# A change to a kernel

A Trainium2 kernel in raw Bass. Each change is traced through the code before it is run; then its result is given, and at the end why.

## The inputs

From the reference program:

~~~python
D_MODEL = 1024
BATCH = 1
SEQ = 512
DEPTH = 1
CHUNK = 64
Q_BLOCK = 128
NORM_EPS = 1e-5
POOL_WIDTH = D_MODEL // 2
POOL_WINDOWS = (2, 4, 8, 16)
POOL_GROUPS = len(POOL_WINDOWS)
POOL_GROUP_DIM = POOL_WIDTH // POOL_GROUPS
DIFF_HEADS = 4
DIFF_HEAD_DIM = 64
DIFF_V_DIM = 2 * DIFF_HEAD_DIM
DIFF_WIDTH = DIFF_HEADS * DIFF_V_DIM
QK_WIDTH = DIFF_HEADS * 2 * DIFF_HEAD_DIM
MIX_WIDTH = POOL_WIDTH + DIFF_WIDTH
IN_WIDTH = POOL_WIDTH + 2 * QK_WIDTH + DIFF_WIDTH
ROT_DIM = DIFF_HEAD_DIM // 4
ROPE_THETA = 500000.0
MEM_LEN = 256
X_HEADS = 4
X_HEAD_DIM = D_MODEL // X_HEADS
N_EXPERTS = 32
TOP_K = 4
D_EXPERT = D_MODEL
SWIGLU_ALPHA = 1.702
SWIGLU_LIMIT = 7.0
EXPERT_BLOCK = 128
HEAD_DIM = 64
RWKV_HEADS = 12
RWKV_WIDTH = RWKV_HEADS * HEAD_DIM
DECAY_LORA = 64
ICLR_LORA = 64
GATE_LORA = 128
ATTN_GROUPS = ((128, 1), (512, 4), (2048, 16))
HEADS_PER_GROUP = 4
ATTN_HEADS = HEADS_PER_GROUP * len(ATTN_GROUPS)
ATTN_WIDTH = ATTN_HEADS * HEAD_DIM
ATTN_BLOCK = 128
def setup_inputs(seed=0):
    out = dict(first_inputs(seed))
    for name, value in second_inputs(seed + 1).items():
        if name != "x":
            out[name + "_2"] = value
    return out
def setup_inputs(seed=0):
    import zlib
    import numpy as np
    out = dict(_drawn_inputs(seed))
    spreads = {}
    factors = {'lambda_k2': 5.774,
     'xattn_norm_g': 8.0,
     'mem_norm_g': 6.171,
     'b_gu': 32.221,
     'b_down': 35.615,
     'g_post_mix_2': 3.784,
     'w2_2': 8.0,
     'lnx_w_2': 4.282,
     'lnx_b_2': 8.0,
     'g_pre_ffn_2': 2.891,
     'g_post_ffn_2': 3.934,
     'ffn_norm_g': 4.378,
     'b_router': 6.622}
    for name, (base, spread) in spreads.items():
        noise = np.random.default_rng([zlib.crc32(name.encode()), seed]).standard_normal(out[name].shape)
        drawn = base * np.exp(spread * noise) if base else spread * noise
        out[name] = __import__('jax').numpy.asarray(drawn.astype(out[name].dtype))
    for name, factor in factors.items():
        out[name] = (out[name] * factor).astype(out[name].dtype)
    return out
~~~

## The kernel

This version passes the check below. Parts that the changes do not touch are left out, as marked.

~~~python
import math
from contextlib import ExitStack, nullcontext
import concourse.bass as bass
from concourse import mybir
from concourse.alu_op_type import AluOpType as ALU
F32 = mybir.dt.float32
F32R = mybir.dt.float32r
BF16 = mybir.dt.bfloat16
I32 = mybir.dt.int32
U32 = mybir.dt.uint32
ACT = mybir.ActivationFunctionType
AX = mybir.AxisListType
P = 128
D = 1024
KD = D // P
S = 512
NT = S // P
MEM = 256
MT = MEM // P
EPS1 = 1e-5
# ... lines 21 to 23 left out
HD = 64
LAM_INIT = 0.2
XH = 4
XD = D // XH
# ... lines 28 to 31 left out
RT = RW // P
# ... lines 33 to 36 left out
SLOT = 2048
NSLOT = 6
UC = 256
# ... lines 40 to 47 left out
NCOLS = sum(n for _, n in COLS.values())
# ... lines 49 to 70 left out
        cols = src.shape[-1] * (src.shape[1] if len(src.shape) == 3 else 1)
        dst = self.buf[:, u % NSLOT, 0:cols]
        return dst.rearrange("p (q n) -> p q n", q=src.shape[1]) if len(src.shape) == 3 else dst
    def load(self, eng, n):
        upto = min(self.next_use + n + NSLOT - 1, self.hold)
        while self.next_load < upto:
            u = self.next_load
            if u >= NSLOT:
                eng.wait_ge(self.used, u - NSLOT + 1)
            eng.dma_start(self.slot(u, self.units[u]), self.units[u]).then_inc(self.landed[u % NSLOT], 16)
            self.next_load += 1
    def take(self, eng, k, cols=UC):
# ... lines 83 to 89 left out
class Machine:
    def __init__(self, nc, ctx, dram, units):
        self.nc, self.dram, self.ctx = nc, dram, ctx
        self.ring = Ring(nc, ctx, units)
        self.psum = ctx.enter_context(nc.psum_tensor("psum", [P, 8, 512], F32))
        self.ps = [self.psum[:, i, :] for i in range(8)]
        self.X = ctx.enter_context(nc.sbuf_tensor("X", [P, NT, D], F32))
        self.cols = ctx.enter_context(nc.sbuf_tensor("cols", [P, NCOLS], F32))
        self.ident = ctx.enter_context(nc.sbuf_tensor("ident", [P, P], F32))
        self.subln = ctx.enter_context(nc.sbuf_tensor("subln_scaled", [P, 1], F32))[:, :]
        self.waited = self.sem("pool_waited")
# ... lines 101 to 106 left out
    def sem(self, name):
        return self.ctx.enter_context(self.nc.semaphore(name))
# ... lines 109 to 113 left out
    def col(self, name, i=0, n=1):
        o, _ = COLS[name]
        return self.cols[:, o + i:o + i + n]
    def const(self, name, more=0):
        o, n = CONST[name]
        return self.dram["consts"][:, o:o + n + more]
    def row(self, name, part=P):
        o, n = ROWS[name]
        return self.dram["rows"][0:1, o:o + n].to_broadcast([part, n])
class Signal:
    def __init__(self, m, name):
        self.sem, self.base = m.named(name)
        self.m, self.name = m, name
    def at(self, n):
        return self.base + n
    def end(self, n):
# ... lines 130 to 147 stand in the diff
    tmp = st.enter_context(nc.sbuf_tensor(m.name("norm_stats"), [P, 4, nt], F32))
    squares, mean, root, scaled, turned, loaded, rowed, stored, whole, rounded = stage_signals(
        m, "norm_squares", "norm_mean", "norm_root", "norm_scaled", "norm_turned", "row_loaded",
# ... lines 151 to 156 left out
    with nc.Block() as block:
        @block.sync
        def _(sp):
            m.ring.load(sp, 0)
        @block.scalar
        def _(act):
            if row is not None:
                act.dma_start(rowb[:, :], row).then_inc(loaded.sem, 16)
            for t in range(nt):
                sink = xn if xn is not src else m.psum[:, 2 * t:2 * t + 2, :].rearrange("p a b -> p (a b)")
                sink = sink[:, t, :] if xn is not src else sink
                nc.scalar.activation(sink, src[:, t, :], ACT.Square,
                                     accum_out=tmp[:, 0, t:t + 1]).then_inc(squares.sem, 1)
# ... lines 170 to 241 left out
            def _(pe):
                for t in range(nt):
                    pe.wait_ge(final.sem, final.at(t + 1))
                    for k in range(KD):
                        last = nc.tensor.transpose(ps[k][:, t * P:(t + 1) * P], xn[:, t, k * P:(k + 1) * P], m.ident[:, :])
                        if t == nt - 1:
                            last.then_inc(turned.sem, 1)
# ... lines 249 to 257 left out
    def __init__(self, m, buffers, ahead=0, widths=None, places=None):
# ... lines 259 to 261 left out
        self.high, self.low = buffers
        self.rounded, self.ready = stage_signals(m, "weights_rounded", "weights_split")
    def parts_of(self, i):
        u, n = self.first + i, SLOT if self.widths is None else self.widths[i]
        high, low = self.places[i][0] if i in self.places else (self.high[:, i % 2, :], self.low[:, i % 2, :])
        return u, self.m.ring.buf[:, u % NSLOT, 0:n], high[:, 0:n], low[:, 0:n]
    def round(self, act, i):
        ring, (u, w, high, low) = self.m.ring, self.parts_of(i)
        act.wait_ge(ring.landed[u % NSLOT], 16 * (u // NSLOT + 1))
        before = self.places[i][1] if i in self.places else i - 2
        if before is not None and before >= 0:
            act.wait_ge(ring.used, self.first + before + 1)
        self.m.nc.scalar.copy(high, w).then_inc(self.rounded.sem, 1)
    def rest(self, dve, i):
        u, w, high, low = self.parts_of(i)
        dve.wait_ge(self.rounded.sem, self.rounded.at(i + 1))
        self.m.nc.vector.tensor_tensor(low, w, high.bitcast(F32), ALU.subtract).then_inc(self.ready.sem, 1)
    def head(self, dve):
        u, w, high, low = self.parts_of(0)
# ... lines 281 to 283 left out
    def take(self, pe, k, cols=UC):
        ring = self.m.ring
# ... lines 286 to 289 left out
        shape = lambda z: z[:, 0:k * cols].rearrange("p (k n) -> p k n", k=k)
        return tuple(shape(z) for z in self.parts_of(i)[2:4])
    def end(self, n):
        self.rounded.end(n), self.ready.end(n)
# ... lines 294 to 302 left out
def split_tiles(m, pe, w, x, ktiles, tiles, i, done, n=S, banks=8):
    for j in range(tiles):
        split_tile(m, w, x, ktiles, j, (i + j) % banks, n).then_inc(done.sem, 1)
def project_first(m, x, split, up, qk, v, y, tabs):
    nc, ps = m.nc, m.ps
    done, freed, loaded, angle, sines, roped, pooled, partner, pool_out, y_rounded = stage_signals(
        m, "tile_done", "tile_freed", "tables_loaded", "angle_step", "sines", "rot_done", "pooled", "partner_used", "pool_done",
        "y_rounded")
# ... lines 311 to 315 left out
    with nc.Block() as block:
        @block.sync
        def _(sp):
            m.ring.load(sp, 8)
# ... lines 320 to 377 left out
        def _(dve):
# ... lines 379 to 429 left out
            for g in range(4):
                V.scalar_tensor_tensor(y_low[:, g, :], ps[4 + g][:, :], m.col("pool_scale", g), y_high[:, g, :].bitcast(F32),
                                       ALU.mult, ALU.subtract)
# ... lines 433 to 460 stand in the diff
    sb = lambda name, shape: st.enter_context(nc.sbuf_tensor(name, shape, F32))
    mask, sc, a, aT = sb("mask_diff", [P, S]), sb("scores", [P, 2, 2, S]), sb("weights", [P, 2, S]), sb("weights_T", [P, 2, S])
    o, sq, stat, small = sb("o", [P, N, P]), sb("o_squares", [P, N, P]), sb("stats", [P, N, 2, 4]), sb("o_stats", [P, 4, N])
    y_high, y_low = y
    loaded, scored, maxed, expd, combined, turned, turned_out, made, out_copied, vs, os_, oturn, y_rounded, squared = stage_signals(
# ... lines 466 to 469 left out
        def _(sp):
            m.ring.load(sp, mod.UNITS)
# ... lines 472 to 594 left out
def add_projection(m, x, split, fetch=None):
    nc, ps = m.nc, m.ps
    done, freed, fetched = stage_signals(m, "tile_done", "tile_freed", "tokens_loaded")
    with nc.Block() as block:
        @block.sync
        def _(sp):
            m.ring.load(sp, 4)
            if fetch is not None:
                sp.dma_start(fetch[0][:, :, :], fetch[1].rearrange("(t p) d -> p t d", p=P)).then_inc(fetched.sem, 16)
                sp.wait_ge(fetched.sem, fetched.at(16))
        @block.tensor
        def _(pe):
            for u in range(4):
                w = split.take(pe, KD)
                for t in range(NT):
                    i = 4 * u + t
                    if i >= 8:
                        pe.wait_ge(freed.sem, freed.at(i - 7))
                    split_token_tile(m, w, x, KD, t, i % 8, t == 0).then_inc(done.sem, 1)
        @block.scalar
        def _(act):
            for u in range(1, 4):
                split.round(act, u)
        @block.vector
        def _(dve):
            for i in range(16):
                if i % 4 == 0 and i < 12:
                    split.rest(dve, i // 4 + 1)
                dve.wait_ge(done.sem, done.at(i + 1))
                z = m.X[:, i % 4, i // 4 * UC:(i // 4 + 1) * UC]
                nc.vector.tensor_tensor(z, ps[i % 8][:, 0:UC], z, ALU.add).then_inc(freed.sem, 1)
    split.end(4), done.end(16), freed.end(16), fetched.end(16 if fetch is not None else 0)
def memory_kv(m, x, split, kT, vm, biases):
    nc, ps = m.nc, m.ps
    done, freed = stage_signals(m, "tile_done", "tile_freed")
    with nc.Block() as block:
        @block.sync
        def _(sp):
            m.ring.load(sp, 8)
        @block.tensor
        def _(pe):
            for u in range(8):
                w = split.take(pe, KD)
                if u >= 4:
                    pe.wait_ge(freed.sem, freed.at(2 * u - 6))
                if u < 4:
                    split_tiles(m, pe, w, x, KD, 2, 2 * u, done, n=MEM)
                    continue
                for t in range(MT):
                    split_token_tile(m, w, x, KD, t, (2 * u + t) % 8, t == 0).then_inc(done.sem, 1)
        @block.gpsimd
        def _(pool):
            biases.split(pool)
        @block.scalar
        def _(act):
            biases.load(act)
            for i in range(16):
                if i % 2 == 0 and i < 14:
                    split.round(act, i // 2 + 1)
                act.wait_ge(done.sem, done.at(i + 1))
                dst = kT[:, i, :] if i < 8 else vm[:, i % 2, (i - 8) // 2 * UC:((i - 8) // 2 + 1) * UC]
                nc.scalar.copy(dst, ps[i % 8][:, 0:UC]).then_inc(freed.sem, 1)
        @block.vector
        def _(dve):
            for u in range(1, 8):
                split.rest(dve, u)
    split.end(8), done.end(16), freed.end(16)
def project_to(m, x, split, dst, tiles):
    nc, ps = m.nc, m.ps
    done, freed = stage_signals(m, "tile_done", "tile_freed")
    with nc.Block() as block:
        @block.sync
        def _(sp):
            m.ring.load(sp, tiles // 2)
        @block.tensor
        def _(pe):
            for u in range(tiles // 2):
                w = split.take(pe, KD)
                if u >= 4:
                    pe.wait_ge(freed.sem, freed.at(2 * u - 6))
                split_tiles(m, pe, w, x, KD, 2, 2 * u, done)
        @block.scalar
        def _(act):
            for i in range(tiles):
                if i % 2 == 0 and i < tiles - 2:
                    split.round(act, i // 2 + 1)
                act.wait_ge(done.sem, done.at(i + 1))
                nc.scalar.copy(dst[:, i, :], ps[i % 8][:, :]).then_inc(freed.sem, 1)
        @block.vector
        def _(dve):
            for u in range(1, tiles // 2):
                split.rest(dve, u)
    split.end(tiles // 2), done.end(tiles), freed.end(tiles)
def cross_attention(m, st, q, kT, vm, o, split):
    nc, ps = m.nc, m.ps
    N = XH * NT
    scale = XD ** -0.5
    sb = lambda name, shape: st.enter_context(nc.sbuf_tensor(name, shape, F32))
    p, pT, stat = sb("x_probs", [P, 4, MEM]), sb("x_probs_T", [P, 2, MT, S]), sb("x_stats", [P, N, 4])
    o_high, o_low = o
    scored, maxed, expd, combined, turned, turned_out, made, out_copied, vs, biased, o_rounded = stage_signals(
        m, "scored", "maxed", "exponentials", "combined", "turned", "turned_copied", "av_done", "av_copied", "soft_step",
        "exp_bias", "y_rounded")
    with nc.Block() as block:
        @block.sync
        def _(sp):
            m.ring.load(sp, 0)
# ... lines 702 to 759 left out
        def _(dve):
            V = nc.vector
            for i in range(N + 5):
# ... lines 763 to 775 left out
                if i >= NT + 4 and (i - 4) % NT == 0:
                    h = (i - 4) // NT - 1
                    for c in range(2):
                        dve.wait_ge(o_rounded.sem, o_rounded.at(2 * h + c + 1))
                        V.tensor_tensor(o_low[:, 2 * h + c, :], ps[6 + c][:, :], o_high[:, 2 * h + c, :].bitcast(F32),
                                        ALU.subtract).then_inc(out_copied.sem, 1)
    scored.end(N), maxed.end(N), expd.end(N), combined.end(N), turned.end(N), turned_out.end(2 * XH)
    made.end(2 * XH), out_copied.end(2 * XH), vs.end(N), biased.end(N), o_rounded.end(2 * XH)
class SplitBiases:
# ... lines 785 to 791 stand in the diff
            act.dma_start(full[E * i:E * i + E, :], m.dram["b_gu"]).then_inc(loaded.sem, 16)
    def split(self, pool):
        Q, full, bias, loaded, step = self.m.nc.gpsimd, self.full, self.bias, self.loaded, self.step
# ... lines 795 to 808 left out
def experts(m, st, lists, members, late, bias, eye, table, hidden):
    nc, ps, ring = m.nc, m.ps, m.ring
    sb = lambda name, shape, dt=F32: st.enter_context(nc.sbuf_tensor(name, shape, dt))
    x = sb("expert_x", [P, D])
    x_high, x_low, h_high, h_low = (sb(n, [P, KD, P], F32R) for n in ("expert_x_high", "expert_x_low", "expert_h_high", "expert_h_low"))
    high, low = sb("weights_high", [P, 4, SLOT], F32R), sb("weights_low", [P, 4, SLOT], F32R)
# ... lines 815 to 820 left out
        h_rounded, h_split, down_done, y_copied, y_stored, sel_g_ready, rounded, ready, onehot, listed = stage_signals(
            m, "index_ready", "x_gathered", "x_turned", "x_rounded", "x_ready", "gu_done", "gate_ready", "gu_freed", "sigmoid_done",
            "h_step", "h_ready", "h_turned", "h_rounded", "h_split", "down_done", "y_copied", "y_stored", "sel_gu_ready",
            "weights_rounded", "weights_split", "rank_onehot", "listed")
# ... lines 825 to 830 left out
    N = UE + DNN - U0
# ... lines 832 to 1073 left out
    nc, ps = m.nc, m.ps
    R0, R1 = CAP // P, S // P
    N = NT * TOPK
    at = lambda kb, name, shape, dt=F32: place.at(kb, f"exit_{name}", shape, dt)
    fetched = [at(32 + 4 * i if i < 15 else 128 + 4 * (i - 15), "fetched", [D]) for i in range(17)]
    xn = [fetched[4 * t if t else 16] for t in range(NT)]
# ... lines 1080 to 1082 left out
    rowb, stat = at(124, "norm_row", [D]), at(140, "norm_stats", [NT, 6])
# ... lines 1084 to 1098 left out
    added, weighed, squares, mean, root, scaled, turned, whole_made, rounded, over_added, diagonal, summed, cleared, dense_turned, dense_copied, shifted, over_tables = stage_signals(
        m, "experts_added", "row_weighed", "norm_squares", "norm_mean", "norm_root", "norm_scaled", "norm_turned",
        "norm_whole", "norm_rounded", "over_added", "gate_diagonal", "rows_summed", "over_cleared", "turned",
        "turned_copied", "shifted", "over_tables")
    landed = [Signal(m, f"fetched{i}") for i in range(N)]
    over_landed = [Signal(m, f"fetched_over{i}") for i in range(4)]
    rows, rows_over = (z.rearrange("e s d -> (e s) d") for z in (table, table_over))
# ... lines 1106 to 1367 left out
        sb = lambda name, shape: st.enter_context(m.nc.sbuf_tensor(m.name(name), shape, F32))
        self.silu_c, self.row, self.ones = sb("silu_c", [P, KD, 32]), sb("mod_row", [P, 2, UC]), sb("mod_ones", [P, 1])
        self.silu, self.made, self.copied, self.turned, self.step, self.cleared = stage_signals(
            m, "silu_done", "mod_made", "mod_copied", "mod_turned", "mod_step", "mod_cleared")
    UNITS = 3 * D // UC
# ... lines 1373 to 1375 left out
    def start(self, act):
        act.wait_ge(self.cleared.sem, self.cleared.at(1))
        self.m.nc.scalar.activation(self.silu_c[:, :, 0], self.m.col("c", 0, KD), ACT.Silu).then_inc(self.silu.sem, 1)
# ... lines 1379 to 1403 left out
        m, V, h = self.m, self.m.nc.vector, self.half
# ... lines 1405 to 1413 left out
def gate_row(m, columns, row):
    nc, ps = m.nc, m.ps
    done, = stage_signals(m, "tile_done")
    with nc.Block() as block:
        @block.sync
        def _(sp):
            m.ring.load(sp, 0)
        @block.tensor
        def _(pe):
            for k in range(KD):
                ins = nc.tensor.matmul(ps[k // 4][:, k % 4 * P:(k % 4 + 1) * P], columns[:, k:k + 1].to_broadcast([P, P]),
                                       m.ident[:, :], start=True, stop=True)
            ins.then_inc(done.sem, 1)
        @block.vector
        def _(dve):
# ... lines 1429 to 1445 stand in the diff
                if j == 0:
                    pe.wait_ge(loaded.sem, loaded.at(48))
                pe.wait_ge(freed.sem, freed.at(j + 1))
                if j >= 4:
                    pe.wait_ge(partner.sem, partner.at(j - 3))
# ... lines 1451 to 1469 left out
        def _(act):
            act.dma_start(rot[:, :], m.const("rot2")).then_inc(loaded.sem, 16)
            act.dma_start(cs[:, :], m.const("cos2")).then_inc(loaded.sem, 16)
            act.dma_start(sn[:, :], m.const("sin2")).then_inc(loaded.sem, 16)
            for i in range(n_qk + n_v):
                if i < n_qk and i % 2 == 0:
                    split.round(act, i // 2 + 1)
                elif i >= n_qk and (i - n_qk) % NT == 0 and i + NT < n_qk + n_v:
                    split.round(act, RT + (i - n_qk) // NT + 1)
                act.wait_ge(done.sem, done.at(i + 1))
                if i < n_qk:
                    nc.scalar.copy(qk[:, i, :], ps[i % 4][:, :]).then_inc(freed.sem, 1)
                else:
                    u, t = (i - n_qk) // NT, (i - n_qk) % NT
                    nc.scalar.copy(v[:, t, u * UC:(u + 1) * UC], ps[i % 4][:, 0:UC]).then_inc(freed.sem, 1)
        @block.vector
        def _(dve):
            V = nc.vector
            def rope(j):
                dve.wait_ge(roped.sem, roped.at(j + 1))
                V.tensor_tensor(t1[:, :], qk[:, j, :], cs[:, :], ALU.mult).then_inc(step.sem, 1)
                V.tensor_tensor(t2[:, :], ps[4 + j % 4][:, :], sn[:, :], ALU.mult).then_inc(partner.sem, 1)
                dve.wait_ge(step.sem, step.at(2 * j + 1))
                dve.wait_ge(partner.sem, partner.at(j + 1))
                V.tensor_tensor(qk[:, j, :], t1[:, :], t2[:, :], ALU.add).then_inc(step.sem, 1)
                dve.wait_ge(step.sem, step.at(2 * j + 2))
            split.rest(dve, 1)
            for t in range(NT):
                V.tensor_scalar(m.X[:, t, :], Z[:, t, :], rr[:, t, 0:1], None, ALU.mult)
            for u in range(2, 4):
                split.rest(dve, u)
            dve.wait_ge(loaded.sem, loaded.at(48))
            for u in range(4, 9):
                split.rest(dve, u)
                rope(2 * u - 8)
                rope(2 * u - 7)
# ... lines 1506 to 1524 stand in the diff
    def blocks(n):
        return [(g, k0 + b) for g, k0, nb, _ in groups(n) for b in range(nb)]
# ... lines 1527 to 1529 left out
    parts = [len(chunks(i % NT)) for i in range(N)]
    before = [sum(parts[:i]) for i in range(N + 1)]
# ... lines 1532 to 1540 stand in the diff
            def scores(i, b):
                u = 3 * i + b
                if u >= 2:
                    pe.wait_ge(masked.sem, masked.at(u - 1))
# ... lines 1545 to 1574 left out
            for i in range(N + 2):
                mod.products(pe, 2 * i)
                for b in range(3):
# ... lines 1578 to 1585 left out
                        outputs(i - 2)
                    if b == 1:
# ... lines 1588 to 1595 stand in the diff
                if i < N:
                    w = len(blocks(i % NT)) * P
                    act.wait_ge(maxed.sem, maxed.at(i + 1))
                    for h in range(2):
                        nc.scalar.activation(sc[:, i % 2, h, 0:w], sc[:, i % 2, h, 0:w], ACT.Exp, bias=stat[:, i, 0, h:h + 1],
# ... lines 1601 to 1608 stand in the diff
                        c = before[a] + k
                        if k == parts[a] // 2:
                            mod.copy(act, 2 * i + 1)
                        act.wait_ge(turned.sem, turned.at(c + 1))
                        nc.scalar.copy(pT[a % 2][h][:, q * P:(q + w) * P], ps[4 + c % 2][:, 0:w * P]).then_inc(turned_out.sem, 1)
                else:
                    mod.copy(act, 1)
            act.wait_ge(out_copied.sem, out_copied.at(N))
            act.dma_start(kept, oT[:, :, :].rearrange("p a s -> p (a s)")).then_inc(stored.sem, 16)
            act.wait_ge(stored.sem, stored.at(16))
        @block.vector
# ... lines 1620 to 1626 stand in the diff
                    if i >= 2:
                        dve.wait_ge(turned.sem, turned.at(before[i - 1]))
                    for b, (g, k0, nb, at) in enumerate(groups(n)):
                        u = 3 * i + b
                        dve.wait_ge(scored.sem, scored.at(u + 1))
# ... lines 1632 to 1645 left out
                if i >= 2:
                    a = i - 2
                    p, n = a // NT, a % NT
                    dve.wait_ge(made.sem, made.at(a + 1))
                    V.tensor_copy(oT[:, p, n * P:(n + 1) * P], ps[6][:, 0:P]).then_inc(out_copied.sem, 1)
# ... lines 1651 to 1658 stand in the diff
    raw, wa, sq = sb("shift_in", [P, 2, 1 + S]), sb("low_rank_in", [P, S]), sb("kk_squares", [P, S])
    bonus_out = sb("bonus_out", [P, S])
    w2a2, heads, reset = sb("w2a2", [P, RW]), sb("heads", [P, P]), sb("reset", [P, S])
    sw, cs, before, a, W, Winv, Wprev, t1 = [m.X[:, i // 2, i % 2 * S:(i % 2 + 1) * S] for i in range(8)]
    loaded, done, freed, low_rank, shifted, tanhed, rated, decayed, scanned, squared, rooted, raised, product, \
        summed, totalled, step, pair_done, stored = stage_signals(
            m, "tables_loaded", "tile_done", "tile_freed", "low_rank_done", "shifted", "tanh_done", "rates_done",
# ... lines 1666 to 1669 left out
    N = len(mu)
    with nc.Block() as block:
        @block.sync
        def _(sp):
            m.ring.load(sp, N // 2)
# ... lines 1675 to 1750 left out
        def _(dve):
            Z = nc.vector
# ... lines 1753 to 1814 left out
    nc, ps = m.nc, m.ps
    ring = m.ring.buf[:, :, :].rearrange("p a b -> p (a b)")
    x = m.X[:, :, :].rearrange("p t d -> p (t d)")
    first, ahead = m.ring.next_use % NSLOT * SLOT, 3
# ... lines 1819 to 1835 left out
    X, BK, XT = [carve(ring, "slots", H12, HD) for _ in range(3)]
# ... lines 1837 to 1841 left out
    tmp = carve(ring, "slots", RT, HD)
# ... lines 1843 to 1848 left out
    sb = lambda name, shape: st.enter_context(nc.sbuf_tensor(name, shape, F32))
    g2, bonus_in, stat = sb("g2", [P, RW]), sb("bonus", [P, RT, S]), sb("y_stats", [P, 5, H12])
# ... lines 1851 to 1916 left out
        def _(sp):
            sp.wait_ge(loaded.sem, loaded.at(160))
            sp.dma_start(g2[:, :], m.dram["g2"]).then_inc(spilled.sem, 16)
            sp.dma_start(bonus_in[:, :, :].rearrange("p j s -> p (j s)"), bonus).then_inc(spilled.sem, 16)
            sp.wait_ge(a_freed.sem, a_done("GT", NT - 1, 1))
            sp.wait_ge(d_freed.sem, d_done("XT", NT - 1, LV - 1, G - 1))
            m.ring.hold = m.ring.next_use + ahead
            m.ring.load(sp, 0)
# ... lines 1925 to 2327 left out
        def _(sp):
            m.ring.load(sp, 12)
            sp.wait_ge(loaded.sem, loaded.at(32))
# ... lines 2331 to 2396 left out
        def _(sp):
            m.ring.load(sp, KF)
        @block.tensor
        def _(pe):
            for i in range(KF):
                w = split.take(pe, KD)
                if i >= 4:
                    pe.wait_ge(freed.sem, freed.at(i - 3))
                split_tiles(m, pe, w, x, KD, 2, 2 * i, done)
        @block.scalar
        def _(act):
            for i in range(KF):
                if i + 1 < KF:
                    split.round(act, i + 1)
                act.wait_ge(done.sem, done.at(2 * i + 1))
                if i >= 2:
                    act.wait_ge(freed.sem, freed.at(i - 1))
                nc.scalar.activation(s[:, i % 2, :], ps[2 * i % 8][:, :], ACT.Silu).then_inc(silu.sem, 1)
        @block.vector
        def _(dve):
            for i in range(KF):
                if i + 1 < KF:
                    split.rest(dve, i + 1)
                dve.wait_ge(silu.sem, silu.at(i + 1))
                dve.wait_ge(done.sem, done.at(2 * i + 2))
                nc.vector.tensor_tensor(F[:, i, :], s[:, i % 2, :], ps[(2 * i + 1) % 8][:, :], ALU.mult).then_inc(freed.sem, 1)
# ... lines 2423 to 2431 left out
        def _(sp):
            m.ring.load(sp, N)
# ... lines 2434 to 2451 left out
        def _(act):
            for u in range(N):
                split.round(act, u)
                nc.scalar.copy(F_high[:, u % 2, :, :], F[:, 2 * u:2 * u + 2, :]).then_inc(rounded.sem, 1)
            for t in range(NT):
                act.wait_ge(done.sem, done.at(t + 1))
                nc.scalar.copy(z[:, t, 0:512], ps[2 * t][:, :])
        @block.vector
        def _(dve):
            for u in range(N):
                split.rest(dve, u)
                dve.wait_ge(rounded.sem, rounded.at(u + 1))
                nc.vector.tensor_tensor(F_low[:, u % 2, :, :], F[:, 2 * u:2 * u + 2, :],
                                        F_high[:, u % 2, :, :].bitcast(F32), ALU.subtract).then_inc(parted.sem, 1)
            for t in range(NT):
                dve.wait_ge(done.sem, done.at(t + 1))
                nc.vector.tensor_copy(z[:, t, 512:1024], ps[2 * t + 1][:, :])
# ... lines 2469 to 2481 left out
class Room:
    def __init__(self, m, st, name, kbytes, base=None):
        self.m, self.base = m, m.nc.sbuf_base if base is None else base
        if st is not None:
            st.enter_context(m.nc.sbuf_tensor(name, [P, kbytes * 256], F32))
    def at(self, kbytes, name, shape, dt=F32):
        return self.m.nc.alloc_sbuf_tensor_at(self.m.name(name), [P] + list(shape), dt, offset=self.base + int(kbytes * 1024))
    def pair(self, kbytes, name, n):
        return tuple(self.at(kbytes + 2 * n * i, f"{name}_{part}", [n, S], F32R) for i, part in enumerate(("high", "low")))
def weight_parts(m, st):
    return tuple(st.enter_context(m.nc.sbuf_tensor(m.name(n), [P, 2, SLOT], F32R)) for n in ("w_high", "w_low"))
# ... lines 2493 to 2505 left out
        def _(sp):
            m.ring.load(sp, 4)
# ... lines 2508 to 2618 left out
class Slots:
    def __init__(self, m, place, idf, oh, rank, tot, gates, slots, flag, dense):
# ... lines 2621 to 2627 stand in the diff
        def step_(ins):
            n[0] += 1
# ... lines 2630 to 2649 left out
def project_and_route(m, o, split, place, top, hidden):
    nc, ps = m.nc, m.ps
    eye, gates, members = top
    xn, hT = [place(4 * i, "xn", [D]) for i in range(2)], [place(8 + 4 * i, "hT", [KD, P]) for i in range(2)]
    row, sink, wr, br = place(16, "row", [D]), place(20, "sink", [2, 512], BF16), place(22, "w_router", [KD, E]), place(23, "b_router", [E])
# ... lines 2655 to 2658 left out
    cst, cstf, chosen = place(29, "triangle", [2, P], BF16), place(12, "triangle_f", [2, P]), place(29.5, "chosen", [NT, E], BF16)
    rank, v8, i8, idf = place(29.75, "ranks", [NT, E]), place(30.25, "top8", [NT, 8]), place(30.375, "top8_i", [NT, 8], U32), place(30.5, "top8_f", [NT, 8])
# ... lines 2661 to 2667 stand in the diff
    with nc.Block() as block:
        @block.sync
        def _(sp):
            sp.dma_start(cstf[:, :, :].rearrange("p a b -> p (a b)"), m.const("before", P)).then_inc(loaded.sem, 16)
            sp.dma_start(iota[:, :], m.const("iota")).then_inc(loaded.sem, 16)
# ... lines 2673 to 2840 left out
            step.end(n[0])
    split.end(4), done.end(4 * NT), loaded.end(LOADS), added.end(2 * NT), squares.end(2 * NT), mean.end(2 * NT), root.end(NT)
# ... lines 2843 to 2848 stand in the diff
    gu = lambda e: [dram["w_gu"][e, k * P:(k + 1) * P, :] for k in range(GUN)]
    down = lambda e: [dram["w_down"][e, k * 2 * P:(k + 1) * 2 * P, :].rearrange("(c p) n -> p c n", p=P) for k in range(DNN)]
# ... lines 2851 to 2860 left out
def program(nc, dram, upto=99):
    with ExitStack() as ctx:
        m = Machine(nc, ctx, dram, plan(dram))
        neglam = ctx.enter_context(nc.sbuf_tensor("neglam", [P, 1], F32))
        m.ring.hold = len(m.ring.units) - (KF // 2 + KF + 4 + 12)
# ... lines 2866 to 2872 stand in the diff
        moe = ctx.enter_context(ExitStack())
        bias = new(moe, "bias", [96, 2 * D], BF16)
# ... lines 2875 to 2877 left out
        with ExitStack() as st:
            y_room = Room(m, st, "y_room", 32)
            y = y_room.pair(0, "y", KD)
            qk, v = new(st, "qk", [P, 8, S]), new(st, "v", [P, NT, 512])
            with ExitStack() as st2:
                x = pair(st2, "hT", KD)
# ... lines 2884 to 2890 stand in the diff
                    rot_a, rot_b = (y_room.at(16 + 2 * i, n, [S]) for i, n in enumerate(("rot_a", "rot_b")))
                    tabs = (rot_a[:, :].bitcast(I32), rot_b, angle, sin, cos, half, y_room.at(24, "rcount", [4 * S]),
                            y_room.at(20, "w_pool", [4, P]), y_room.at(8, "rot", [P + 1]), y_room.at(9, "window", [2, 16 + S]),
# ... lines 2894 to 2901 stand in the diff
                with ExitStack() as st3:
                    diff_attention(m, st3, qk, v, neglam[:, 0:1], y, Modulation(m, st3, cols2, 0), split)
                add_projection(m, y, split, (mem, dram["mem"]))
        if upto < 3: return finish(m)
        with ExitStack() as st:
# ... lines 2907 to 2909 left out
            with ExitStack() as st2:
                xn, memT = new(st2, "mem_n", [P, MT, D]), pair(st2, "mem_T", KD, MEM)
# ... lines 2912 to 2915 left out
            with ExitStack() as st2:
                split = Split(m, weight_parts(m, st2))
                xn = q[:, :, :].rearrange("p k s -> p (k s)").rearrange("p (t d) -> p t d", t=NT)
# ... lines 2919 to 2923 left out
            hidden = nc.dram_tensor("hidden", (S, D), F32).ap()
            with ExitStack() as st2:
# ... lines 2926 to 2932 left out
                lists, ranked = project_and_route(m, x, split, place, (eye, gates, members), hidden)
# ... lines 2934 to 2937 left out
        table = nc.dram_tensor("expert_table", (E, CAP, D), F32).ap()
        table_over = nc.dram_tensor("expert_table_over", (E, S - CAP, D), F32).ap()
        with ExitStack() as st:
# ... lines 2941 to 2943 left out
            weights = tuple(mix_place.at(92 + 16 * i, f"w_{n}", [2, SLOT], F32R) for i, n in enumerate(("high", "low")))
            split = Split(m, weights)
            Z, rr = mix_place.at(32, "final_row", [NT, D]), mix_place.at(140.125, "final_scales", [NT, 2])
# ... lines 2947 to 2950 left out
        with ExitStack() as st:
            room = Room(m, st, "mix_room", 124)
# ... lines 2953 to 2965 stand in the diff
                with ExitStack() as st3:
                    rwkv_inputs(m, st3, x, split, R, K, V, KA, B, wend, pg, kept["bonus"])
# ... lines 2968 to 2999 left out
        def _(sp):
            for u in range(max(0, m.ring.next_load - NSLOT), m.ring.next_load):
                sp.wait_ge(m.ring.landed[u % NSLOT], 16 * (u // NSLOT + 1))
# ... lines 3003 to 3085 left out
~~~

## The check

Each version is built for the chip and then run in the instruction-level simulator with its race detector on. The run must end, and the outputs must be finite and agree with the reference within bounds. A version can fail by a data race, a semaphore race, a deadlock, NaN or inf, wrong values, a read of memory that it has not written, or a refusal by the build. The simulator fills memory that was never written with NaN and refuses most reads of bytes that still belong to an earlier tile.

## Change 1, to the kernel above

~~~diff
--- before.py
+++ after.py
@@ -130,18 +130,6 @@
         self.m.counts[self.name] = self.base + n
 def stage_signals(m, *names):
     return [Signal(m, n) for n in names]
-def start(m):
-    nc = m.nc
-    loaded = Signal(m, "loaded")
-    with nc.Block() as block:
-        @block.sync
-        def _(sp):
-            sp.dma_start(m.X[:, :, :], m.dram["x"].rearrange("(t p) d -> p t d", p=P)).then_inc(loaded.sem, 16)
-            sp.dma_start(m.cols[:, :], m.dram["cols"]).then_inc(loaded.sem, 16)
-            sp.dma_start(m.ident[:, :], m.const("ident")).then_inc(loaded.sem, 16)
-            m.ring.load(sp, 0)
-            sp.wait_ge(loaded.sem, loaded.at(48))
-    loaded.end(48)
 def norm(m, st, src, nt, eps, xn, width=D, row=None, gate=None, dst=None, parts=None, scale=None, shift=None,
          spill=None, out=None, split=None):
     nc, ps = m.nc, m.ps
@@ -433,28 +421,6 @@
             angle.end(n[0])
     split.end(8), done.end(20), freed.end(20), loaded.end(64), sines.end(2), pooled.end(4), partner.end(8)
     roped.end(8), pool_out.end(4), y_rounded.end(4)
-def lambda_column(m, st, neglam):
-    nc = m.nc
-    rows = st.enter_context(nc.sbuf_tensor("lambda_rows", [P, 2, 2, HD], F32))
-    tmp = st.enter_context(nc.sbuf_tensor("lambda_tmp", [P, 8], F32))
-    loaded, step, exps = stage_signals(m, "row_loaded", "lambda_step", "lambda_exp")
-    with nc.Block() as block:
-        @block.sync
-        def _(sp):
-            sp.dma_start(rows[:, :, :, :].rearrange("p a b d -> p (a b d)"), m.row("lambdas")).then_inc(loaded.sem, 16)
-        @block.scalar
-        def _(act):
-            act.wait_ge(step.sem, step.at(2))
-            nc.scalar.activation(tmp[:, 2:4], tmp[:, 0:2], ACT.Exp).then_inc(exps.sem, 1)
-        @block.vector
-        def _(dve):
-            dve.wait_ge(loaded.sem, loaded.at(16))
-            nc.vector.tensor_tensor(rows[:, :, 0, :], rows[:, :, 0, :], rows[:, :, 1, :], ALU.mult).then_inc(step.sem, 1)
-            dve.wait_ge(step.sem, step.at(1))
-            nc.vector.tensor_reduce(tmp[:, 0:2], rows[:, :, 0, :], AX.X, ALU.add).then_inc(step.sem, 1)
-            dve.wait_ge(exps.sem, exps.at(1))
-            nc.vector.scalar_tensor_tensor(neglam, tmp[:, 3:4], -LAM_INIT, tmp[:, 2:3], ALU.add, ALU.subtract)
-    loaded.end(16), step.end(2), exps.end(1)
 def diff_attention(m, st, qk, v, neglam, y, mod, split):
     nc, ps = m.nc, m.ps
     N = DH * NT
@@ -785,7 +751,7 @@
     def __init__(self, m, st, bias):
         self.m, self.bias = m, bias
         self.full = st.enter_context(m.nc.sbuf_tensor("bias_full", [96, 2 * D], F32))
-        self.loaded, self.step = stage_signals(m, "biases_loaded", "bias_step")
+        self.loaded, self.step = stage_signals(m, "biases_loaded", "small_step")
     def load(self, act):
         m, full, loaded = self.m, self.full, self.loaded
         for i in range(3):
@@ -1429,17 +1395,23 @@
             dve.wait_ge(done.sem, done.at(1))
             nc.vector.tensor_copy(row, m.psum[:, 0:2, :].rearrange("p a b -> p (a b)"))
     done.end(1)
-def project_attention(m, st, x, split, qk, v, Z, rr):
+def project_attention(m, st, x, split, qk, v, Z, rr, masks, kept_X):
     nc, ps = m.nc, m.ps
     sb = lambda name, shape, dt=F32: st.enter_context(nc.sbuf_tensor(name, shape, dt))
     rot, cs, sn, t1, t2 = sb("rot2", [P, P]), sb("cos2", [P, S]), sb("sin2", [P, S]), sb("rot2_a", [P, S]), sb("rot2_b", [P, S])
     done, freed, loaded, step, partner, roped = stage_signals(
         m, "tile_done", "tile_freed", "tables_loaded", "rope_step", "partner_used", "rot_done")
+    X_stored, masks_loaded = stage_signals(m, "X_stored", "row_loaded")
     n_qk, n_v = 2 * RT, 3 * NT
     with nc.Block() as block:
         @block.sync
         def _(sp):
+            for b, name in zip(masks, ("mask_mod4", "mask_mod16", "mask_band")):
+                sp.dma_start(b[:, :], m.const(name)).then_inc(masks_loaded.sem, 16)
+            sp.dma_start(kept_X, m.X[:, :, :].rearrange("p a b -> p (a b)")).then_inc(X_stored.sem, 16)
             m.ring.load(sp, 9)
+            sp.wait_ge(masks_loaded.sem, masks_loaded.at(48))
+            sp.wait_ge(X_stored.sem, X_stored.at(16))
         @block.tensor
         def _(pe):
             def turn(j):
@@ -1506,19 +1478,18 @@
             rope(10)
             rope(11)
     split.end(9)
-    done.end(n_qk + n_v), freed.end(n_qk + n_v), loaded.end(48), step.end(2 * n_qk), partner.end(n_qk), roped.end(n_qk)
-def dilated_attention(m, st, qk, v, oT, kept, kept_X, mod, split, room):
+    X_stored.end(16), masks_loaded.end(48), done.end(n_qk + n_v), freed.end(n_qk + n_v), loaded.end(48), step.end(2 * n_qk), partner.end(n_qk), roped.end(n_qk)
+def dilated_attention(m, st, qk, v, oT, kept, masks, mod, split, room):
     nc, ps = m.nc, m.ps
     N = 2 * NT
     sb = lambda name, shape, dt=F32: st.enter_context(nc.sbuf_tensor(name, shape, dt))
-    masks = [sb("mask4", [P, S]), sb("mask16", [P, S]), sb("mask_band", [P, 2 * P])]
     sc, stat = room[0], sb("dil_stats", [P, N, 3, 2])
     flat = m.X[:, :, :].rearrange("p t d -> p (t d)")
     W = 10 * P
     pT = [[flat[:, 0:W], flat[:, W:2 * W]], [flat[:, 2 * W:3 * W], room[1][:, :]]]
-    loaded, scored, masked, maxed, expd, combined, turned, turned_out, made, out_copied, vs, stored, X_stored = stage_signals(
-        m, "tables_loaded", "scored", "masked", "maxed", "exponentials", "combined", "turned", "turned_copied", "av_done",
-        "av_copied", "soft_step", "rows_stored", "X_stored")
+    scored, masked, maxed, expd, combined, turned, turned_out, made, out_copied, vs, stored = stage_signals(
+        m, "scored", "masked", "maxed", "exponentials", "combined", "turned", "turned_copied", "av_done",
+        "av_copied", "soft_step", "rows_stored")
     def groups(n):
         b = min(2, n + 1)
         return [(1, 0, n + 1, 0), (2, 0, n + 1, n + 1), (0, n + 1 - b, b, 2 * (n + 1))]
@@ -1532,9 +1503,7 @@
     with nc.Block() as block:
         @block.sync
         def _(sp):
-            sp.dma_start(kept_X, m.X[:, :, :].rearrange("p a b -> p (a b)")).then_inc(X_stored.sem, 16)
             m.ring.load(sp, mod.UNITS)
-            sp.wait_ge(X_stored.sem, X_stored.at(16))
         @block.tensor
         def _(pe):
             T = nc.tensor
@@ -1588,8 +1557,6 @@
                         mod.products(pe, 2 * i + 1)
         @block.scalar
         def _(act):
-            for b, name in zip(masks, ("mask_mod4", "mask_mod16", "mask_band")):
-                act.dma_start(b[:, :], m.const(name)).then_inc(loaded.sem, 16)
             mod.start(act)
             for i in range(N + 1):
                 mod.copy(act, 2 * i)
@@ -1601,8 +1568,6 @@
                                              accum_out=stat[:, i, 1, h:h + 1]).then_inc(expd.sem, 1)
                 if i >= 1:
                     a = i - 1
-                    if a == 0:
-                        act.wait_ge(X_stored.sem, X_stored.at(16))
                     if a >= 2:
                         act.wait_ge(made.sem, made.at(a - 1))
                     for k, (h, q, w) in enumerate(chunks(a % NT)):
@@ -1620,7 +1585,6 @@
         def _(dve):
             V = nc.vector
             mod.clear(dve)
-            dve.wait_ge(loaded.sem, loaded.at(48))
             for i in range(N + 2):
                 if i < N:
                     n = i % NT
@@ -1651,8 +1615,8 @@
                 if i == N:
                     split.head(dve)
             mod.finish(dve)
-    loaded.end(48), scored.end(3 * N), masked.end(3 * N), maxed.end(N), expd.end(2 * N), combined.end(2 * N)
-    turned.end(before[N]), turned_out.end(before[N]), made.end(N), out_copied.end(N), vs.end(N), stored.end(16), X_stored.end(16)
+    scored.end(3 * N), masked.end(3 * N), maxed.end(N), expd.end(2 * N), combined.end(2 * N)
+    turned.end(before[N]), turned_out.end(before[N]), made.end(N), out_copied.end(N), vs.end(N), stored.end(16)
 def rwkv_inputs(m, st, x, split, R, K, V, KA, B, wend, pg, bonus):
     nc, ps = m.nc, m.ps
     sb = lambda name, shape, dt=F32: st.enter_context(nc.sbuf_tensor(name, shape, dt))
@@ -2621,7 +2585,7 @@
         self.m, self.tables, self.dense = m, (idf, oh, rank, tot, gates, slots, flag), dense
         self.shares = place(10, "gate_shares", [NT, TOPK, E])
         self.sf, self.so, self.of = place(0, "slots_f", [NT, TOPK]), place(0.125, "slots_pair", [2, NT, TOPK]), place(0.375, "over", [1])
-        self.step, = stage_signals(m, "route_step")
+        self.step, = stage_signals(m, "small_step")
     def make(self, dve):
         V, (idf, oh, rank, tot, gates, slots, flag), sf, so, of = self.m.nc.vector, self.tables, self.sf, self.so, self.of
         n = [0]
@@ -2661,7 +2625,7 @@
     lg, tot, stat, sm = place(30.625, "logits", [E]), place(30.75, "totals", [E]), place(30.875, "stats", [NT, 5]), place(31, "gate_tmp", [2, NT])
     done, loaded, added, squares, mean, root, scaled, even_stored, odd_stored, turned, copied, logit, parted, step, exps, ranked, scored, onehot, listed = stage_signals(
         m, "tile_done", "tables_loaded", "norm_rowed", "norm_squares", "norm_mean", "norm_root", "norm_scaled", "norm_stored", "rows_stored", "norm_turned",
-        "turned_copied", "logits_done", "x_parted", "route_step", "gate_exp", "ranked", "scored", "rank_onehot", "listed")
+        "turned_copied", "logits_done", "x_parted", "small_step", "small_exp", "ranked", "scored", "rank_onehot", "listed")
     half = lambda h: slice(512 * h, 512 * h + 512)
     stored = (even_stored, odd_stored)
     LOADS = 16 * 7
@@ -2843,6 +2807,71 @@
     scaled.end(2 * NT), even_stored.end(8 * NT), odd_stored.end(8 * NT), turned.end(2 * NT), copied.end(2 * NT), logit.end(NT), parted.end(NT), exps.end(2)
     ranked.end(NT), scored.end(NT + 1), onehot.end(1), listed.end(1)
     return (ix, oc, iota, tok), (idf, oh, rank, tot)
+def first_norm(m, st, xn, parts, scale, split, neglam):
+    nc, ps = m.nc, m.ps
+    sb = lambda name, shape: st.enter_context(nc.sbuf_tensor(name, shape, F32))
+    rows, tmp, stat = sb("lambda_rows", [P, 2, 2, HD]), sb("lambda_tmp", [P, 4]), sb("norm_stats", [P, 4, NT])
+    high, low = parts
+    loaded, row_loaded, step, exps, squares, mean, root, scaled, turned, rounded = stage_signals(
+        m, "loaded", "row_loaded", "small_step", "small_exp", "norm_squares", "norm_mean", "norm_root", "norm_scaled", "norm_turned",
+        "norm_rounded")
+    fetched = [Signal(m, f"x_fetched{t}") for t in range(NT)]
+    with nc.Block() as block:
+        @block.sync
+        def _(sp):
+            sp.dma_start(rows[:, :, :, :].rearrange("p a b d -> p (a b d)"), m.row("lambdas")).then_inc(row_loaded.sem, 16)
+            for t in range(NT):
+                sp.dma_start(m.X[:, t, :], m.dram["x"][t * P:(t + 1) * P, :]).then_inc(fetched[t].sem, 16)
+                if t == 0:
+                    sp.dma_start(m.ident[:, :], m.const("ident")).then_inc(loaded.sem, 16)
+                    sp.dma_start(m.cols[:, :], m.dram["cols"]).then_inc(loaded.sem, 16)
+            m.ring.load(sp, 0)
+        @block.tensor
+        def _(pe):
+            pe.wait_ge(loaded.sem, loaded.at(32))
+            for t in range(NT):
+                pe.wait_ge(scaled.sem, scaled.at(t + 1))
+                for k in range(KD):
+                    last = nc.tensor.transpose(ps[k][:, t * P:(t + 1) * P], xn[:, t, k * P:(k + 1) * P], m.ident[:, :])
+                    if t == NT - 1:
+                        last.then_inc(turned.sem, 1)
+        @block.scalar
+        def _(act):
+            act.wait_ge(step.sem, step.at(2))
+            nc.scalar.activation(tmp[:, 2:4], tmp[:, 0:2], ACT.Exp).then_inc(exps.sem, 1)
+            for t in range(NT):
+                act.wait_ge(fetched[t].sem, fetched[t].at(16))
+                nc.scalar.activation(xn[:, t, :], m.X[:, t, :], ACT.Square, scale=1.0 / 32, accum_out=stat[:, 0, t:t + 1]).then_inc(squares.sem, 1)
+                act.wait_ge(mean.sem, mean.at(2 * t + 1))
+                nc.scalar.activation(stat[:, 2, t:t + 1], stat[:, 1, t:t + 1], ACT.Sqrt).then_inc(root.sem, 1)
+            split.round(act, 0)
+            for k in range(KD):
+                act.wait_ge(turned.sem, turned.at(k + 1))
+                nc.scalar.activation(high[:, k, :], ps[k][:, :], ACT.Identity, scale=scale[:, k:k + 1]).then_inc(rounded.sem, 1)
+        @block.vector
+        def _(dve):
+            V = nc.vector
+            dve.wait_ge(row_loaded.sem, row_loaded.at(16))
+            V.tensor_tensor(rows[:, :, 0, :], rows[:, :, 0, :], rows[:, :, 1, :], ALU.mult).then_inc(step.sem, 1)
+            dve.wait_ge(step.sem, step.at(1))
+            V.tensor_reduce(tmp[:, 0:2], rows[:, :, 0, :], AX.X, ALU.add).then_inc(step.sem, 1)
+            dve.wait_ge(exps.sem, exps.at(1))
+            V.scalar_tensor_tensor(neglam, tmp[:, 3:4], -LAM_INIT, tmp[:, 2:3], ALU.add, ALU.subtract)
+            for t in range(NT):
+                dve.wait_ge(squares.sem, squares.at(t + 1))
+                V.tensor_scalar(stat[:, 1, t:t + 1], stat[:, 0, t:t + 1], EPS1, None, ALU.add).then_inc(mean.sem, 1)
+                dve.wait_ge(root.sem, root.at(t + 1))
+                V.reciprocal(stat[:, 3, t:t + 1], stat[:, 2, t:t + 1]).then_inc(mean.sem, 1)
+                dve.wait_ge(mean.sem, mean.at(2 * t + 2))
+                V.tensor_scalar(xn[:, t, :], m.X[:, t, :], stat[:, 3, t:t + 1], None, ALU.mult).then_inc(scaled.sem, 1)
+            split.rest(dve, 0)
+            for k in range(KD):
+                dve.wait_ge(rounded.sem, rounded.at(k + 1))
+                V.scalar_tensor_tensor(low[:, k, :], ps[k][:, :], scale[:, k:k + 1], high[:, k, :].bitcast(F32), ALU.mult, ALU.subtract)
+    loaded.end(32), row_loaded.end(16), step.end(2), exps.end(1), squares.end(NT), mean.end(2 * NT), root.end(NT), scaled.end(NT)
+    turned.end(KD), rounded.end(KD)
+    for z in fetched:
+        z.end(16)
 def plan(dram):
     tiled = lambda name, n0, n1: [dram[name][u] for u in range(n0, n1)]
     units = tiled("w_in", 0, 8) + tiled("w_ada", 0, 12) + tiled("w_out", 0, 4) + tiled("w_ckv", 0, 8) + tiled("w_cq", 0, 4) + tiled("w_co", 0, 4)
@@ -2866,7 +2895,6 @@
         kept = {n: nc.dram_tensor(f"kept_{n}", (P, w), F32).ap() for n, w in (
             ("X", NT * D), ("oT", 2 * S), ("bonus", RT * S))}
         cols2 = ctx.enter_context(nc.sbuf_tensor("modulation", [P, 6, KD], F32))
-        start(m)
         new = lambda st, name, shape, dt=F32: st.enter_context(nc.sbuf_tensor(name, shape, dt))
         pair = lambda st, name, n, w=S: (new(st, f"{name}_high", [P, n, w], F32R), new(st, f"{name}_low", [P, n, w], F32R))
         mix_place = Room(m, None, "mix_place", 0)
@@ -2884,7 +2912,7 @@
                 split = Split(m, weight_parts(m, st2))
                 xn = y_room.at(0, "xn", [NT, D])
                 with ExitStack() as st3:
-                    norm(m, st3, m.X, NT, EPS1, xn, parts=x, scale=m.col("attn_norm_g", 0, 8), split=split)
+                    first_norm(m, st3, xn, x, m.col("attn_norm_g", 0, 8), split, neglam[:, :])
                 with ExitStack() as st3:
                     flat = mem[:, :, :].rearrange("p a b -> p (a b)")
                     angle, sin, cos, half = (flat[:, i * S:(i + 1) * S] for i in range(4))
@@ -2894,8 +2922,6 @@
                             rot_a, rot_b)
                     up = new(st3, "pooled_in", [P, 4, 16 + S])
                     project_first(m, x, split, up, qk, v, y, tabs)
-            with ExitStack() as st2:
-                lambda_column(m, st2, neglam[:, :])
             if upto < 2: return finish(m)
             with ExitStack() as st2:
                 split = Split(m, weight_parts(m, st2), ahead=Modulation.UNITS)
@@ -2953,13 +2979,15 @@
             assert room.base == mix_place.base
             R, B, K, V, KA = (room.at(32 + 12 * i, f"rwkv_{n}", [RT, S]) for i, n in enumerate(("r", "b", "k", "v", "ka")))
             qk, v = room.at(56, "dil_qk", [2 * RT, S]), room.at(80, "dil_v", [NT, RW])
-            with ExitStack() as st2:
-                project_attention(m, st2, x, split, qk, v, Z, rr)
-            split = Split(m, weights, ahead=Modulation.UNITS)
-            with ExitStack() as st2:
-                oT = new(st2, "dil_oT", [P, 2, S])
-                dilated_attention(m, st2, qk, v, oT, kept["oT"], kept["X"], Modulation(m, st2, cols2, 1), split,
-                                  (room.at(32, "dil_scores", [2, 2, 10 * P]), room.at(100, "dil_probs_T", [10 * P])))
+            with ExitStack() as st_masks:
+                masks = [new(st_masks, "mask4", [P, S]), new(st_masks, "mask16", [P, S]), new(st_masks, "mask_band", [P, 2 * P])]
+                with ExitStack() as st2:
+                    project_attention(m, st2, x, split, qk, v, Z, rr, masks, kept["X"])
+                split = Split(m, weights, ahead=Modulation.UNITS)
+                with ExitStack() as st2:
+                    oT = new(st2, "dil_oT", [P, 2, S])
+                    dilated_attention(m, st2, qk, v, oT, kept["oT"], masks, Modulation(m, st2, cols2, 1), split,
+                                      (room.at(32, "dil_scores", [2, 2, 10 * P]), room.at(100, "dil_probs_T", [10 * P])))
             if upto < 6: return finish(m)
             with ExitStack() as st2:
                 wend, pg = new(st2, "rwkv_wend", [P, RT, 8]), new(st2, "rwkv_gate_in", [P, S])
~~~

### Trace

1. The hunks, in order.
 - `start` is removed. It loaded `m.X`, `m.cols` and `m.ident`, waited for 48 on `loaded`, and called `ring.load(sp, 0)`.
 - `lambda_column` is removed. It used `lambda_rows`, `lambda_tmp`, `lambda_step` and `lambda_exp`, and wrote `neglam`.
 - `SplitBiases`, `Slots` and `project_and_route` rename their signals to `small_step` and `small_exp`.
 - `project_attention` gains `masks` and `kept_X`. Its sync queue now loads three masks and stores `m.X` to `kept_X`, with signals `X_stored` and `row_loaded`.
 - `dilated_attention` loses those loads, that store and their waits.
 - `first_norm` is new. It touches `m.X`, `xn`, PSUM banks 0 to 7, and four `x_fetched{t}` semaphores.
 - `program` calls `first_norm`, drops the two old calls, and allocates the masks in `st_masks` around both attention stages.

2. Does every reader of `m.ident`, `m.cols` and `m.X` in `first_norm` wait for its load? The ident and cols DMAs add 32 to `loaded`, and PE waits for `loaded.at(32)`, the full total, before its first transpose. ScalarE reads `scale` from `cols` only after `turned.at(k + 1)`, which PE raises after that wait. VectorE reads `scale` after `rounded.at(k + 1)`, one link further on. Tile t of X has its own semaphore, and ScalarE waits for 16 on it. VectorE reads `m.X[:, t, :]` after `squares` and `root`, both behind that wait. Each load is covered.

3. The lambda part. The row load gives 16 on `row_loaded`, and VectorE waits for it. The multiply makes step 1, which is waited on. The reduce writes `tmp[:, 0:2]` and makes step 2. ScalarE waits for 2, writes `tmp[:, 2:4]` and makes exps 1. VectorE waits for that and writes `neglam`. `tmp` has 4 columns, exactly those used. ScalarE waits on `step` before the norm loop and VectorE does its lambda work before its own loop, so no cycle forms.

4. The norm loop.
 - At t=0 ScalarE squares with scale 1/32, so the sum of x²/1024 is the mean over 1024. VectorE adds EPS1 and makes mean 1. ScalarE waits for 1, takes the root and makes root 1. VectorE waits for that, takes the reciprocal and makes mean 2, waits for 2, and scales into `xn`, making scaled 1.
 - At t=2 the mean waits are 5 and 6; at t=3 they are 7 and 8, and the total of 8 matches `mean.end(2 * NT)`.
 - The Square writes `xn[:, t, :]` and VectorE overwrites it after `squares.at(t + 1)`, so that write-after-write pair is ordered.
 - PE reads `xn` after `scaled.at(t + 1)`.

5. Could banks collide at the end of `first_norm`? PE raises `turned` only on its last-tile transposes, in k order, and the TensorE page of the Trainium skill states that matmuls complete in program order. So ScalarE reads bank k after PE's last write there, while PE may be in bank k+1. VectorE reads bank k after `rounded.at(k + 1)`, when ScalarE's read of bank k is complete. With k=0, 4 and 7 no two engines share a bank.

6. Do the merged signal names overlap in life? `first_norm` ends `step` at 2 and `exps` at 1 before any printed later stage constructs its signal. `SplitBiases` is used in `memory_kv`, which comes before `project_and_route`. The construction and end of `SplitBiases` are left out, so its exact count cannot be formed. The printed lines show no overlap. `Slots` and `project_and_route` already shared one name before the rename.

7. Space. The masks add 2048 + 2048 + 1024 = 5120 bytes while `project_attention` runs. Its own tensors are 512 + 4*2048 = 8704 bytes, so above the 124 KiB room stand 13824 bytes, ending at 137.5 KiB if they follow the room directly. `rr` sits at 140.125 KiB from the same base, so the masks do not push the tables onto it. For the limit, `rwkv_inputs` alone needs 4104 + 3*2048 + 3072 + 512 + 2048 = 15880 bytes above the same room, more than 13824. The masks fit.

8. Mask ordering. The three loads give 48 on `row_loaded`, and the sync engine waits for `masks_loaded.at(48)` before its block body ends. `dilated_attention` reads the masks in a later block, so dropping `dve.wait_ge(loaded.sem, loaded.at(48))` takes nothing away if block ends order the engines, the pattern by which the old `start` published its loads.

9. Now the moved X store: `sp.dma_start(kept_X, m.X[:, :, :]...).then_inc(X_stored.sem, 16)`. It is the fourth DMA issued by the sync queue, with no wait before it, and it reads all four tiles of `m.X`. Does anything in the same block write `m.X`? VectorE runs `split.rest(dve, 1)` and then, for t in 0 to 3, `V.tensor_scalar(m.X[:, t, :], Z[:, t, :], rr[:, t, 0:1], None, ALU.mult)`. Each writes [P, 1024] of exactly the bytes the store reads.

10. Is there an edge from store to write? VectorE's only wait before the first write is inside `rest`: `dve.wait_ge(self.rounded.sem, self.rounded.at(2))`. ScalarE raises that in `split.round(act, 1)`, after waiting for `ring.landed` of that weight unit, and possibly `ring.used`. Those concern weights. `m.ring.load(sp, 9)` is issued after the store on the same queue, but the unit may have been loaded earlier. The landing of a load issued before the store would not order it. `X_stored` is waited on only by sync. No edge runs from store completion to the write.

11. Is there an edge from write to store? The sync engine waits for nothing before issuing it. The tensor_scalars carry no `then_inc`. In the old code the store stood in `dilated_attention`'s block, after the whole `project_attention` block, and `X_stored` protected the later overwrite by `pT`, which uses `flat` of `m.X`. The store was therefore ordered on both sides, and now is not ordered with the scalings.

12. What would the values be? The old store kept Z times rr, the normalised row. The new one reads whatever `m.X` held before, or a mixture. `kept_X` would be wrong too, but the readers of `kept["X"]` are in left-out lines. Wrong values would show only in later stages, while the unordered pair is met in this block.

13. The removed `act.wait_ge(X_stored.sem, ...)` in `dilated_attention` guarded ScalarE's writes to `pT`, which lie over `m.X`. The sync wait for `X_stored.at(16)` in `project_attention`'s block stands ahead of these, so this side closes.

14. Weighing. `first_norm`, the renames and the mask lifetime hold as far as printed. The fault met first, on every schedule, is the `kept_X` DMA reading `m.X` while VectorE writes it in one block with no ordering either way. That is a data race in SBUF, expected before any wrong value reaches an output.

Verdict before the run: it fails with a data race (chance of passing: 3 in 100).

### Result

The version failed with a data race.

~~~text
RaceCondition: Single-core race (core 0)
WRITE(X) without proper synchronization with prior op READ(X) that updates X_stored to 16, but this WRITE only waited on X_stored >= 0. The prior op is SDMA packets on HWDGE queue of SP (qSPDynamicHW) engines 0,1,2,3,4,5,6,7,8,9,10,11,12,13,14,15 (#453 on engine 0).
Prior Instruction I-6948 :  SP DMACopy out=[dt.float32@kept_X_set:[[4096, 128], [1, 4096]]] in=[dt.float32@X_set:[[4096, 128], [1, 4096]]] queue=qSPDynamicHW mode=Copy oob_is_err=True cce_op=AluOpType.bypass single_packet=False ant_dge_precooked=True  update:S[X_stored]+=16
Current Instruction I-7685 : DVE TensorScalarPtr out=[dt.float32@X_set:[[4096, 128], [1, 1024]]] in=[dt.float32@final_row71_5685_set:[[4096, 128], [1, 1024]], dt.float32@final_scales72_5686_set:[[8, 128], [1, 1]]] op0=AluOpType.mult reverse0=False op1=AluOpType.bypass reverse1=False apply_transpose=False is_tensor_scalar_addr=False is_scalar_tensor_tensor=False is_tensor_tensor_scan=False negate_second_output=False 
~~~

## Trying a fix

Steps 9 to 11 found this: DMA I-6948 reads `m.X` for `kept_X`, I-7685 writes it having waited on `X_stored >= 0`. The store must follow all four row writes. It stays here, but after `ring.load`, since `split.rest(dve, 1)` may need those loads.

~~~diff
--- before.py
+++ after.py
@@ -1402,5 +1402,5 @@
     done, freed, loaded, step, partner, roped = stage_signals(
         m, "tile_done", "tile_freed", "tables_loaded", "rope_step", "partner_used", "rot_done")
-    X_stored, masks_loaded = stage_signals(m, "X_stored", "row_loaded")
+    X_stored, masks_loaded, scaled = stage_signals(m, "X_stored", "row_loaded", "norm_scaled")
     n_qk, n_v = 2 * RT, 3 * NT
     with nc.Block() as block:
@@ -1409,6 +1409,7 @@
             for b, name in zip(masks, ("mask_mod4", "mask_mod16", "mask_band")):
                 sp.dma_start(b[:, :], m.const(name)).then_inc(masks_loaded.sem, 16)
+            m.ring.load(sp, 9)
+            sp.wait_ge(scaled.sem, scaled.at(NT))
             sp.dma_start(kept_X, m.X[:, :, :].rearrange("p a b -> p (a b)")).then_inc(X_stored.sem, 16)
-            m.ring.load(sp, 9)
             sp.wait_ge(masks_loaded.sem, masks_loaded.at(48))
             sp.wait_ge(X_stored.sem, X_stored.at(16))
@@ -1468,5 +1469,5 @@
             split.rest(dve, 1)
             for t in range(NT):
-                V.tensor_scalar(m.X[:, t, :], Z[:, t, :], rr[:, t, 0:1], None, ALU.mult)
+                V.tensor_scalar(m.X[:, t, :], Z[:, t, :], rr[:, t, 0:1], None, ALU.mult).then_inc(scaled.sem, 1)
             for u in range(2, 4):
                 split.rest(dve, u)
@@ -1479,5 +1480,5 @@
             rope(11)
     split.end(9)
-    X_stored.end(16), masks_loaded.end(48), done.end(n_qk + n_v), freed.end(n_qk + n_v), loaded.end(48), step.end(2 * n_qk), partner.end(n_qk), roped.end(n_qk)
+    scaled.end(NT), X_stored.end(16), masks_loaded.end(48), done.end(n_qk + n_v), freed.end(n_qk + n_v), loaded.end(48), step.end(2 * n_qk), partner.end(n_qk), roped.end(n_qk)
 def dilated_attention(m, st, qk, v, oT, kept, masks, mod, split, room):
     nc, ps = m.nc, m.ps
~~~

Four increments and a wait for `scaled.at(NT)` put every row write before the DMA, so it keeps Z times rr. No compute engine waits for the store, so the sync wait closes no cycle. Reusing `norm_scaled` adds no semaphore, and its count advances by 4. The remaining risk is a left-out stage that still holds that name, or a later fault hidden by this race; both seem small. Chance of passing: 88 in 100.

The patched version passed the check.

The pass confirms the edge from the four writes of `m.X` to the store, and that the new wait closes no cycle in the simulator; the patched version was not run on a chip. It cures the fault. It gives up the store's early issue: the store now also follows the call `m.ring.load(sp, 9)`. The stored data does not need that order, but with the new wait placed before the call the scalings might wait for a weight unit that the call had still to load. The old place in `dilated_attention` would also be ordered, but would undo the move. That no left-out stage holds `norm_scaled` was a guess.

## Why change 1 failed

A write of bytes that a DMA reads must be ordered with that DMA, in the direction that gives the intended data. The ordering half of the rule comes from the message; the direction comes from the code, which kept Z times rr. Before the change the block boundary after `project_attention` put the store behind the scalings. A wait on `X_stored` before the scalings would have ordered the pair but stored the old X.

A chip could be harmed too. Nothing orders the two, so the store may read X before the scaled row exists, or while it is written, and per the Trainium skill's DMA page only the full completion count says a transfer is finished. The effect on an output is not run.

The trace in hindsight. The forecast was right, and by the real cause. Steps 9 to 11 decided it, and the result bears them out. The recounts hold: 8704 and 13824 bytes in step 7, mean waits 5 to 8 in step 4, 48 on `row_loaded` in step 8. The patched version keeps `first_norm`, the merged signal names and the mask lifetime, so its pass settles the doubts of steps 2 to 8 for the simulator only. Step 6 rested partly on left-out lines of `SplitBiases`, and step 8 on block ends ordering the engines. Step 12's wrong values are not run.

To carry over. When a store of a buffer moves into an earlier block, list every write of that buffer in the new block and look for a wait, direct or through other engines, in the direction that gives the intended data; a completion wait only on the issuing queue does not by itself hold back another engine's write in the same block.
